# A change to a kernel

A Trainium2 kernel in raw Bass. Each change is traced through the code before it is run; then its result is given, and at the end why.

## The inputs

From the reference program:

~~~python
D_MODEL = 1024
BATCH = 1
SEQ = 256
DEPTH = 2
N_A_LAYERS = DEPTH // 2
N_B_LAYERS = DEPTH - N_A_LAYERS
CHUNK = 128
GMLP_WIDTH = 2 * D_MODEL
GMLP_GROUPS = 16
GMLP_GROUP_DIM = GMLP_WIDTH // GMLP_GROUPS
N_HEADS = 16
HEAD_DIM = D_MODEL // N_HEADS
Q_BLOCK = 128
FFN_HIDDEN = -(-8 * D_MODEL // (3 * 256)) * 256
EPS = 1e-6
CHUNK_2 = 64
HEAD_DIM_2 = 64
ROPE_THETA = 10000.0
D_FF = 2816
DSA_Q_BLOCK = 32
A_HEADS = D_MODEL // (4 * HEAD_DIM_2)
A_VDIM = 2 * HEAD_DIM_2
B_HEADS = D_MODEL // (2 * HEAD_DIM_2)
IDX_HEADS = 8
IDX_DIM = 32
TOPK_MAX = 256
C_HEADS = D_MODEL // HEAD_DIM_2
C_LEFT_CHUNKS = 8
MAX_REL = 256
REL_TABLE = MAX_REL + CHUNK_2
MIX_WIDTH = A_HEADS * A_VDIM + B_HEADS * HEAD_DIM_2
EVEN_SIZES = (2 * A_HEADS * HEAD_DIM_2, 2 * A_HEADS * HEAD_DIM_2, A_HEADS * A_VDIM,
              B_HEADS * HEAD_DIM_2, B_HEADS * HEAD_DIM_2, B_HEADS * HEAD_DIM_2,
              IDX_HEADS * IDX_DIM, IDX_DIM, IDX_HEADS)
EVEN_PROJ = sum(EVEN_SIZES)
def setup_inputs(seed=0):
    out = dict(first_inputs(seed))
    for name, value in second_inputs(seed + 1).items():
        if name != "x":
            out[name + "_2"] = value
    return out
def setup_inputs(seed=0):
    import zlib
    import numpy as np
    out = dict(_drawn_inputs(seed))
    spreads = {}
    factors = {'a_b_in': 5.176,
     'a_ln_g': 4.747,
     'a_ln_b': 52.954,
     'kv_ada_b': 2.995,
     'k_norm_g': 4.038,
     'b_q_norm_g': 3.518,
     'even_subln_2': 60.931,
     'odd_rel_bias_2': 5.204,
     'norm_g_2': 2.816}
    for name, (base, spread) in spreads.items():
        noise = np.random.default_rng([zlib.crc32(name.encode()), seed]).standard_normal(out[name].shape)
        drawn = base * np.exp(spread * noise) if base else spread * noise
        out[name] = __import__('jax').numpy.asarray(drawn.astype(out[name].dtype))
    for name, factor in factors.items():
        out[name] = (out[name] * factor).astype(out[name].dtype)
    return out
~~~

## The kernel

This version passes the check below. Parts that the changes do not touch are left out, as marked.

~~~python
from contextlib import ExitStack
import numpy as np
import concourse.bass as bass
from concourse import mybir
F32 = mybir.dt.float32
F32R = mybir.dt.float32r
ALU = mybir.AluOpType
ACT = mybir.ActivationFunctionType
AX_X = mybir.AxisListType.X
D = 1024
T = 256
F = 2816
# ... lines 13 to 22 left out
    def add(name, src, lead, kt, groups, first=0):
# ... lines 24 to 27 left out
        (gs, g0), (us, u0) = gate, up
# ... lines 29 to 71 left out
    out, at = [], 0
# ... lines 73 to 77 left out
def stream():
    main = []
    for name, kt, groups, first in projections():
        for gi, parts in enumerate(groups, first):
# ... lines 82 to 90 left out
    items = [ada[4], ada[0], early[0], ada[5], ada[1], early[1], ada[6], ada[2], early[2], ada[7], ada[3], *late]
# ... lines 92 to 104 left out
    for kind, parts, k0, k, n, tag in items:
# ... lines 106 to 160 left out
        self.sem, self.n, self.at = sem, 0, {}
# ... lines 162 to 179 left out
        signal.at[key] = signal.n
# ... lines 181 to 183 left out
        self.bufs, self.turn, self.place, self.ends, self.before = bufs, 0, {}, {}, {}
# ... lines 185 to 188 left out
        before = self.before[key] = self.ends.get(i)
# ... lines 190 to 196 left out
        self.turn, self.ends = 0, {}
def build(nc, c_d, w_d, col_d, cst_d, x_d, row_d, bs_d, ws_d, rel_d, out_d):
    ctx = ExitStack()
    with ctx:
# ... lines 201 to 208 left out
        at = [0]
# ... lines 210 to 310 left out
        DER = {key: n for n, key in enumerate(["first", "a_out", "dn0", "q", "o"] + [("row", n) for n in ("a_out", "dn0", "o", "dn1")])}
# ... lines 312 to 315 left out
        PLAIN = {"dn1": 0, "dn2": 2, "even_out": 4, "dn3": 6, "dn4": 8, "odd_out": 10}
# ... lines 317 to 338 left out
        pairs = Ring([Pair(0), Pair(1), Pair(2)])
# ... lines 340 to 342 left out
        s_r, t_r, o_r = Ring([bank[2], bank[3]]), Ring([bank[4], bank[5]]), Ring([bank[6], bank[7]])
        rings = [ta, tb, Sb, Pb, PT, rl, pairs, fillp, ixp, misc, s_r, t_r, o_r]
        every, _ = stream()
        items = [it for it in every if it[0] != "rows"]
        row_off = {it[6]: it[1] for it in every if it[0] == "rows"}
        pieces = [i for i, it in enumerate(items) if it[0] == "mm"]
        order = {i: j for j, i in enumerate(pieces)}
        of_group = {}
        for j, i in enumerate(pieces):
            of_group.setdefault(items[i][6], []).append(j)
# ... lines 353 to 359 left out
        s_sc, s_tr, s_pv = signal("scores"), signal("turned"), signal("values")
# ... lines 361 to 364 left out
        s_rs, s_mod, s_x, s_y = signal("rs"), signal("mod"), signal("x_new"), signal("y_scaled")
# ... lines 366 to 368 left out
        for name, gi in of_group:
# ... lines 370 to 373 left out
        def units(kind):
            out = []
            if kind == "even":
                for h in range(4):
                    for qb in range(2):
                        subs = [(aq[r, h, 128 * qb:128 * qb + 128], ak[r, h, 0:128 * (qb + 1)])
                                for r in (slice(0, 64), slice(64, 128))]
                        out.append(dict(u=len(out), h=h, tile=h, qb=qb, nk=128 * (qb + 1), rows=slice(0, 128), subs=subs,
                                        kind="a", last=qb == 1, first=qb == 0))
            qq, kk, heads = {"fox": (qT, kT, 16), "even": (bq, bk, 8), "odd": (oq, ok, 16)}[kind]
            t0 = len(out) // 2
            for pair in range(heads // 2):
                for qb, h in ((qb, h) for qb in range(2) for h in (2 * pair, 2 * pair + 1)):
                    r = slice(64 * (h % 2), 64 * (h % 2) + 64)
                    nk = 128 * (qb + 1)
                    out.append(dict(u=len(out), h=h, tile=t0 + h // 2, qb=qb, nk=nk, rows=r,
                                    subs=[(qq[r, h // 2, 128 * qb:128 * qb + 128], kk[r, h // 2, 0:nk])],
                                    kind={"fox": "f", "even": "b", "odd": "o"}[kind],
                                    last=h % 2 == 1 and qb == 1, first=h % 2 == 0 and qb == 0))
            return out
        class Fill:
            def __init__(self, steps):
                self.steps, self.done = steps, set()
            def step(self):
                said = next(self.steps, "end")
                if said == "end":
                    return False
                if said:
                    self.done.add(said)
                return True
            def until(self, name):
                while name not in self.done:
                    assert self.step(), name
            def finish(self):
                while self.step():
                    pass
        def st_row(kind, u, s):
            n = u["u"] if kind != "even" else 2 * u["u"] + s if u["u"] < 8 else 8 + u["u"]
            return n + {"fox": 0, "even": 32, "odd": 0}[kind]
        def by_pairs(us):
            out = []
            for u in us:
                if out and len(u["subs"]) == 1 and len(out[-1]) == 1 and len(out[-1][0]["subs"]) == 1:
                    out[-1].append(u)
# ... lines 418 to 424 stand in the diff
                    if next(g, "end") == "end":
                        later.remove(g)
                for lag, name in ((3, "turn"), (4, "values"), (2, "normalise"), (1, "exps"), (0, "scores")):
                    if 0 <= i - lag < len(steps):
                        for at_u, at_lag, what in needs:
                            if steps[i - lag][0]["u"] >= at_u and lag == at_lag:
                                fill.until(what)
                        if name in stages:
                            stages[name](steps[i - lag])
                for _ in range(rate(i)):
# ... lines 435 to 440 stand in the diff
                for _ in g:
                    pass
            later.clear()
        def each(work):
            def all_of(step):
# ... lines 446 to 451 stand in the diff
        ODD_NEEDS = [(16, 0, "second"), (16, 4, "own")]
        def fox_rate(i):
            return 2 if i < 5 else 1
        def even_rate(i):
            return 3 if i < 6 else 1
        def odd_rate(i):
            return 2 if i < 7 else 1
        def hf_done(hv, m, c):
            if hv == 14 and c:
                return s_sideact, ("out", m)
            if hv in (1, 2, 5) and c:
                return s_hi, ("h", hv, 7, m)
            return s_y, ("hf", hv, m, c)
        def bank_of(name, g, m):
            ring = fillp if g == 0 and name in ("o", "even_out", "odd_out") else pairs
            return ring.of((name, g)).rows[:, m, :]
        def tensor_program(e):
# ... lines 469 to 471 left out
            def weights(j):
                kind, off, parts, k0, kt, n, tag = items[pieces[j]]
                w_h = wh[j % NW][:, 0:kt * n].rearrange("p (k n) -> p k n", k=kt)
                w_l = low[pieces[j] % NRAW][:, 0:kt * n].rearrange("p (k n) -> p k n", k=kt)
                return w_h, w_l, k0, kt, n
            def group(name, gi, src, end, ring=pairs, between=None):
                js = of_group[(name, gi)]
                pair, before = ring.begin((name, gi), end)
                hi, lo, key = src
                for j in js:
                    if between and j == js[1]:
# ... lines 483 to 485 left out
                    def product(m, k, w, xx, fresh, stop=False):
                        return mm(pair.tiles[:, m, :], w[:, k, m * 128:(m + 1) * 128], xx[:, k0 + k, :],
                                  fresh and j == js[0] and k == 0 and m % 2 == 0, stop)
# ... lines 489 to 491 left out
                    if before and j == js[0]:
                        q.wait_ge(*before)
                    q.wait_ge(s_wh, j)
                    if j == js[-1]:
# ... lines 496 to 521 left out
            def row_products(name, gi, j, k, m, src, ring):
                js = of_group[(name, gi)]
                hi, lo, key = src
                w_h, w_l, k0, kt, n = weights(j)
                out = ring.of((name, gi)).rows[:, m, 0:n]
                at = k0 + k
                cols_ = slice(128 * m, 128 * m + 128)
                q.wait_ge(s_wh, j)
                q.wait_ge(s_hi, key(at, m))
                mm(out, hi[:, at, cols_], w_h[:, k, :], j == js[0] and k == 0, False)
                q.wait_ge(s_wl, j)
                mm(out, hi[:, at, cols_], w_l[:, k, :], False, False)
                q.wait_ge(s_lo, key(at, m))
                last = j == js[-1] and k == kt - 1
                ins = mm(out, lo[:, at, cols_], w_h[:, k, :], False, last)
                if last:
                    q.then_inc(ins, s_mm, (name, gi, m))
                    if m == 1:
                        s_mm.at["piece", j] = s_mm.at[name, gi, "end"] = s_mm.n
                elif m == 1 and k == kt - 1:
                    q.then_inc(ins, s_mm, ("piece", j))
            def first_rows(name, gi, m, src):
                js = of_group[(name, gi)]
                hi, lo, key = src
                cols_ = slice(128 * m, 128 * m + 128)
                for j in js:
                    w_h, w_l, k0, kt, n = weights(j)
                    out = pairs.of((name, gi)).rows[:, m, 0:n]
                    for k in range(kt):
                        q.wait_ge(s_wh, j)
                        q.wait_ge(s_hi, key(k0 + k, m))
                        mm(out, hi[:, k0 + k, cols_], w_h[:, k, :], j == js[0] and k == 0, False)
                        q.wait_ge(s_wl, j)
                        ins = mm(out, hi[:, k0 + k, cols_], w_l[:, k, :], False, False)
                for j in js:
                    w_h, w_l, k0, kt, n = weights(j)
                    out = pairs.of((name, gi)).rows[:, m, 0:n]
                    for k in range(kt):
                        q.wait_ge(s_lo, key(k0 + k, m))
                        ins = mm(out, lo[:, k0 + k, cols_], w_h[:, k, :], False, j == js[-1] and k == kt - 1)
                    if j == js[-1]:
# ... lines 563 to 567 left out
            def row_begin(name, gi, end, ring=pairs):
                pair, before = ring.begin((name, gi), end)
                if before:
                    q.wait_ge(*before)
            def row_group(name, gi, src, end, ring=pairs, between=None, upto=None):
                js = of_group[(name, gi)]
                row_begin(name, gi, end, ring)
                for j in js[:upto]:
                    if between and j == js[1]:
                        between()
                    kt = items[pieces[j]][4]
                    if j == js[-1]:
                        for m in range(2):
                            for k in range(kt):
                                row_products(name, gi, j, k, m, src, ring)
                            yield
                    else:
                        for k in range(kt):
                            for m in range(2):
                                row_products(name, gi, j, k, m, src, ring)
# ... lines 588 to 590 left out
                    pass
            def whole(*args, **kw):
# ... lines 593 to 599 stand in the diff
                    for j in js:
# ... lines 601 to 607 stand in the diff
                        work()
            def h(v):
                return hh, hl, lambda k, m: ("h", v, k, m)
# ... lines 611 to 628 left out
            def turning(name, m, c):
                def work():
                    o = NORMS[name]
                    if o["early"]:
                        turn_h(o["hv"], m, c, xs, (s_x, ("xs", name, m, c)))
# ... lines 634 to 644 stand in the diff
                src = h(NORMS[name]["hv"])
                if NORMS[name]["early"]:
# ... lines 647 to 650 left out
                else:
                    tile_by_tile(to, gi, of_group[(to, gi)], src, {5: both[:1], 6: both[1:]})
            def out_groups(name, src, after_first=None):
                rows(name, 0, src, (s_y, (name, 0, 1)), between=after_first)
                rows(name, 1, src, (s_y, (name, 1, 1)), upto=-2)
                tail(name, src)
# ... lines 657 to 715 left out
                small_tiles(key, ring, C("bd64"), ta.of((key,)), lambda n: (2 * n, 2 * n + 1), (s_root, key))
            def rope(key, kind, nt, ring):
# ... lines 718 to 723 stand in the diff
                        q.wait_ge(*what)
                    subs = [(u, s) for u in step for s in range(len(u["subs"]))]
                    for u, s in subs:
                        b, before = s_r.begin((kind, "s", u["u"], s), (s_red, (kind, u["u"], s)))
                        if before:
                            q.wait_ge(*before)
                    for u, s in subs:
                        l, r = u["subs"][s]
                        ins = mm(s_r.of((kind, "s", u["u"], s))[:, 0:u["nk"]], l, r, True, not extra)
                        if not extra:
                            q.then_inc(ins, s_sc, (kind, u["u"], s))
                    if extra:
                        for u, s in subs:
                            nk, h = u["nk"], u["h"]
                            rr = slice(32 * (h % 4), 32 * (h % 4) + 32)
                            ins = mm(s_r.of((kind, "s", u["u"], s))[:, 0:nk], dL[rr, 128 * u["qb"]:128 * u["qb"] + 128],
                                     dR[rr, h // 4, 0:nk], False, True)
                            q.then_inc(ins, s_sc, (kind, u["u"], s))
                def turn(u):
                    b, before = t_r.begin((kind, "t", u["u"]), (s_pt, (kind, u["u"])))
# ... lines 744 to 751 left out
                def values(step):
                    tile, qb = step[0]["tile"], step[0]["qb"]
                    if step[0]["first"]:
                        b, before = o_r.begin((kind, "o", tile), (s_side, (kind, "o", tile)))
                        if kind == "even" and tile >= 4:
                            o_r.ends[o_r.place[kind, "o", tile]] = (s_lo, ("h", 8, tile, 1))
                        if before:
                            q.wait_ge(*before)
                    b = o_r.of((kind, "o", tile))
# ... lines 761 to 764 left out
                    for kb in range(qb + 1):
                        for u in step:
                            p = PT.of((kind, u["u"]))
# ... lines 768 to 774 stand in the diff
                head_norm("q1", t_r)
                yield "second"
                yield from group("gate1", 0, h(3), (s_gate, ("gate", 1)), fillp)
                yield "own"
                steps = row_group("o", 0, h(4), (s_y, ("o", 0, 1)), fillp)
                for _ in range(4):
                    next(steps)
                    yield
                for _ in range(40):
                    yield
                yield from steps
            def even_fill():
                for g in range(2):
                    yield from group("bqk", g, h(7), (s_sq, (("rope", "bqk", g),)), fillp)
                    yield
                    yield
                    rope(("rope", "bqk", g), "64", 4, t_r)
                yield "b"
                yield from row_group("bv", 0, h(7), (s_sideact, ("v", "bv", 1)), fillp)
                yield "bv"
                for _ in range(4):
                    yield
                yield
                for n in range(2):
                    b, before = t_r.begin(("oa", n), (s_root, ("oa", n)))
                    q.wait_ge(*before)
                    q.wait_ge(s_sq, ("oa",))
# ... lines 802 to 805 left out
                yield
                steps = row_group("even_out", 0, h(8), (s_y, ("even_out", 0, 1)), fillp)
                for _ in range(4):
                    next(steps)
                    yield
                for _ in range(40):
                    yield
                yield from steps
            def odd_fill():
                yield from group("oq", 1, h(11), (s_side, ("oq", 1)), fillp)
                yield
                yield
                yield from group("ok", 1, h(11), (s_side, ("ok", 1)), fillp)
                yield "second"
                yield from row_group("ov", 1, h(11), (s_sideact, ("v", "ov1", 1)), fillp)
                for _ in range(3):
                    yield
                yield "own"
                steps = row_group("odd_out", 0, h(12), (s_y, ("odd_out", 0, 1)), fillp)
                for _ in range(4):
                    next(steps)
                    yield
                for _ in range(40):
                    yield
                yield from steps
            def into_attention():
                fillp.ends[0] = pairs.ends.get(0)
                for i in range(2):
                    s_r.ends[i], t_r.ends[i], o_r.ends[i] = pairs.ends.get(1), pairs.ends.get(2), misc.ends.get(i)
                pairs.ends.clear()
                misc.ends.clear()
            def cross(out_of):
                for ring in out_of:
                    for before in ring.ends.values():
# ... lines 840 to 847 stand in the diff
                row_begin("a_v", g, (s_side, ("a_v", g)))
            for g in range(3):
                for k in range(4):
                    for m in range(2):
                        row_products("a_v", g, of_group[("a_v", g)][0], k, m, h(0), pairs)
            for g in range(3):
                for m in range(2):
                    for k in range(4):
                        row_products("a_v", g, of_group[("a_v", g)][1], k, m, h(0), pairs)
# ... lines 857 to 867 left out
            for n in range(4):
                p, before = pairs.begin(("sp", n), (s_side, ("spt", n)))
# ... lines 870 to 890 left out
            row_begin("kv_v", 1, (s_sideact, ("vv", 1)))
            tile_by_tile("kv_v", 1, of_group[("kv_v", 1)], h(2), {6: [lambda: head_norm("kv_k1")]})
# ... lines 893 to 896 left out
            attention("fox", units("fox"), fill, fox_rate, FOX_NEEDS,
                      lambda u: ((lambda kb: vv[:, kb, 64 * u["h"]:64 * u["h"] + 64]), [(s_sideact, ("vv", 1))]),
                      lambda u: [(s_side, ("qk", "q" if u["u"] < 16 else "q1")), (s_side, "dR")], True)
            end_attention("fox")
            gain_row("o")
            fill.finish()
            pairs.ends[0] = fillp.ends.pop(0, pairs.ends[0])
            b, before = misc.begin("lam", (s_sideact, "lam"))
# ... lines 905 to 912 stand in the diff
            head("dn2", "av", 0, (s_sideact, ("v", "av", 1)))
            rs_row("dn2")
# ... lines 915 to 934 left out
            for n in range(2):
                ixp.bufs[n], ixp.ends[n] = pairs.begin(("ix", n), (s_sideact, ("rl", 0, 5 + 2 * n)))
            steps = group("aqk", 1, h(7), (s_sq, (("rope", "aqk", 1),)))
            for qb, jj, n in ((1, 0, 2), (1, 1, 2), (0, 0, 2), (0, 1, 2)):
                index_scores(qb, jj)
                for _ in range(n):
                    next(steps)
# ... lines 942 to 946 left out
            for n in range(4):
                fill.step()
                if n == 1:
                    rope(("rope", "aqk", 1), "64", 4, t_r)
            attention("even", units("even"), fill, even_rate, EVEN_NEEDS,
                      lambda u: ((lambda kb: av[:, kb, 128 * u["h"]:128 * u["h"] + 128]), [(s_sideact, ("v", "av", 1))])
                      if u["kind"] == "a" else
                      ((lambda kb: bv[:, kb, 64 * u["h"]:64 * u["h"] + 64]), [(s_sideact, ("v", "bv", 1))]),
                      lambda u: [(s_side, ("rope", "aqk", 1))] if u["kind"] == "a" else [(s_side, ("rope", "bqk", 1))])
# ... lines 956 to 963 stand in the diff
            head("dn4", "ov", 0, (s_sideact, ("v", "ov0", 1)))
            rs_row("dn4")
# ... lines 966 to 971 left out
            attention("odd", units("odd"), fill, odd_rate, ODD_NEEDS,
                      lambda u: ((lambda kb: ov[:, kb, 64 * u["h"]:64 * u["h"] + 64]), [(s_sideact, ("v", "ov%d" % (u["u"] // 16), 1))]),
                      lambda u: [(s_side, ("oq", u["u"] // 16)), (s_side, ("ok", u["u"] // 16))])
# ... lines 975 to 982 stand in the diff
        class Ahead:
            def __init__(self, make):
                self.make, self.item, self.part, self.used, self.limit = make, 0, 0, 0, len(pieces)
            def upto(self, j):
                while self.item <= pieces[min(j, len(pieces) - 1)] and self.item < len(items):
                    self.rest()
            def rest(self):
                if self.part:
                    while self.part:
# ... lines 992 to 995 left out
            def quarter(self):
                i = self.item
                parts = 2 if items[i][0] == "ada" else 4
# ... lines 999 to 1001 left out
            def nibble(self):
                i = self.item
                if i == len(items):
                    return
                before = i - NRAW
                landed = before < 0 or items[before][0] == "ada" or order[before] < self.used
                if landed and (items[i][0] == "ada" or order[i] < min(self.used + NW, self.limit)):
                    self.quarter()
            def group(self, name, gi, between=None, ahead=NW, upto=None):
                for n, j in enumerate(of_group[(name, gi)][:upto]):
                    if between and n == 1:
                        between()
                    self.upto(j + (ahead if n == 0 else NW) - 1)
                    self.used = j + 1
            def next(self, name, n):
                self.upto(of_group[(name, 1)][-1] + n)
            def first(self, name, gi):
# ... lines 1019 to 1024 stand in the diff
                js = of_group[(name, gi)]
                for j in js:
                    self.upto(j)
                    kt, n = items[pieces[j]][4:6]
                    for _ in range(kt if j != js[-1] else n // 128 if mode == "T" else 2):
                        yield
                    self.used = j + 1
        def taken(i):
            return (s_mm, ("piece", order[i])) if items[i][0] == "mm" else (s_ada, i)
        def scalar_program(e):
            q = Queue(e)
            def make(i, part, parts):
                if items[i][0] == "ada":
                    return
                j, (kt, n) = order[i], items[i][4:6]
# ... lines 1040 to 1062 left out
            def first_h(tiles):
                for m in tiles:
                    s = tb.of(("h", 0, m - m % 2))
                    q.wait_ge(s_y, ("h", 0, m))
# ... lines 1067 to 1105 left out
            def shifted_hi(name, m, c):
# ... lines 1107 to 1110 left out
                if c:
                    q.wait_ge(s_y, ("hf", hv, m, c))
# ... lines 1113 to 1152 left out
            def gain_row(name, before):
                for c in range(2):
                    q.wait_ge(s_aux, ("row", name, c))
                    if before:
                        q.wait_ge(s_y, (before, 1, 1))
# ... lines 1158 to 1165 left out
            def out_groups(name, after_first=None):
                ahead.group(name, 0, between=after_first)
                y_first(name)
                ahead.tail(name)
                boundary(name)
            def ffn(f, name, before=None):
                t, dn = str(f), "dn" + str(f)
                scaled = not NORMS[name]["early"]
                for i in range(6):
# ... lines 1175 to 1183 left out
                    for m in range(2):
                        q.wait_ge(s_mm, (*gate, m))
                        kw = {}
                        if scaled:
                            q.wait_ge(s_rs, (name, "x", m))
                            kw = dict(scale=sums(name, m, RX))
                        q.then_inc(e.activation(a[:, m, 0:128 * nt], pairs.of(gate).rows[:, m, 0:128 * nt], ACT.Silu, **kw),
# ... lines 1191 to 1197 left out
            def head_squares(key, ring=pairs):
# ... lines 1199 to 1215 left out
            def rope_copy(name, gi, end, ring=pairs):
# ... lines 1217 to 1221 left out
            def scaled_rows(key, dst, name, gi, rc, ring=pairs):
# ... lines 1223 to 1232 left out
            def attention(kind, us, fill, rate, needs, split):
                later = []
                def exps(u):
# ... lines 1236 to 1244 left out
                def turn(u):
# ... lines 1246 to 1250 left out
                    q.then_inc(e.activation(pt[:, 0:u["nk"]], t_r.of((kind, "t", u["u"]))[:, 0:u["nk"]], ACT.Copy), s_pt, key)
                def values(u):
                    if u["last"]:
# ... lines 1254 to 1260 stand in the diff
                q.then_inc(e.activation(hh[:, tile, :], src, ACT.Copy), s_hi, ("h", hv, tile, 1))
                s_hi.at["h", hv, tile, 0] = s_hi.n
# ... lines 1263 to 1269 left out
            def split_even(u):
                yield
                if u["tile"] >= 4:
                    tile_hi(8, u["tile"], o_r.of(("even", "o", u["tile"]))[:, 0:T], (s_pv, ("even", u["u"])))
# ... lines 1274 to 1276 left out
            def out_steps(name):
                steps = ahead.steps(name, 0, "N")
                for _ in range(4):
                    next(steps)
                    yield
                for _ in range(40):
                    yield
                yield from steps
            def fox_fill():
                yield from ahead.steps("q1", 0, "T")
                head_squares("q1", fillp)
                yield
                head_roots("q1", t_r)
                yield "second"
                yield from ahead.steps("gate1", 0, "T")
                gate_sigmoid(1, fillp)
                waiting("fox", 4, gT)
                yield "own"
                yield from out_steps("o")
            def even_fill():
                for g in range(2):
                    yield from ahead.steps("bqk", g, "T")
                    rope_copy("bqk", g, (s_side, ("rope", "bqk", g)), fillp)
                    yield
                    yield
                yield "b"
                yield from ahead.steps("bv", 0, "N")
                scaled_rows("bv", bv, "bv", 0, "dn2", fillp)
                yield "bv"
                for _ in range(4):
                    yield
                a, before = ta.begin(("oa",), (s_aux, ("oa", 1)))
                q.wait_ge(*before)
                q.wait_ge(s_side, ("even", "o", 3))
                q.then_inc(e.activation(a[:, :, :], oa[:, :, :], ACT.Square), s_sq, ("oa",))
                yield
                head_roots("oa", t_r, 1.0 / 128)
# ... lines 1314 to 1320 left out
                yield from out_steps("even_out")
            def odd_fill():
                yield from ahead.steps("oq", 1, "T")
                yield
                yield
                yield from ahead.steps("ok", 1, "T")
                yield "second"
                yield from ahead.steps("ov", 1, "N")
# ... lines 1329 to 1331 left out
                waiting("odd", 12, oq)
                yield "own"
                yield from out_steps("odd_out")
# ... lines 1335 to 1340 left out
            ahead.upto(0)
            first_h((0, 1))
            ahead.upto(1)
            first_h((2, 3))
            ahead.upto(3)
# ... lines 1346 to 1353 left out
            for g in range(3):
                ahead.upto(6 + g)
                gelu_v(g)
            ahead.upto(10)
# ... lines 1358 to 1366 left out
            ahead.upto(11)
# ... lines 1368 to 1371 left out
            def gelu_u(g):
# ... lines 1373 to 1377 left out
                for m in range(4):
                    ins = e.activation(a[:, m, :], pairs.of(("a_u", g)).tiles[:, m, :], ACT.Gelu_apprx_tanh,
# ... lines 1380 to 1393 left out
            def values(key, name, gi, dst):
                for m in range(2):
                    q.wait_ge(s_mm, (name, gi, m))
                    q.then_inc(e.activation(dst[:, m, :], pairs.of((name, gi)).rows[:, m, :], ACT.Copy), s_sideact, (key, m))
# ... lines 1398 to 1400 left out
            values(("vv", 0), "kv_v", 0, vv[:, :, 0:512])
# ... lines 1402 to 1481 left out
        def vector_program(e):
# ... lines 1483 to 1517 left out
            def first_h_of(j, acols, ready):
# ... lines 1519 to 1523 left out
                for m in (2 * j, 2 * j + 1):
                    o = s[:, m % 4, :]
                    q.then_inc(stt(o, xT[:, m, :], acols[:, m:m + 1], rsx[:, :], ALU.mult, ALU.mult), s_y, ("h", 0, m))
# ... lines 1527 to 1551 left out
            def h_parts(hv, m, acols, shift):
                for c in range(2):
# ... lines 1554 to 1560 left out
                    if shift is None:
                        q.then_inc(tt(o, b, along(acols[:, k]), ALU.mult), s_y, key)
                    else:
                        q.then_inc(tt(o, b, along(acols[:, k]), ALU.mult), s_side, key)
                        q.wait_ge(s_side, key)
                        q.then_inc(tt(o, o, along(shift[:, k]), ALU.add), s_y, key)
# ... lines 1567 to 1579 left out
            def new_x(name, m):
                over_root((name, "y"), m)
                q.wait_ge(s_rs, (name, "y", m))
                for c in range(2):
                    f = slice(512 * c, 512 * c + 512)
                    q.wait_ge(s_y, (name, c, m))
# ... lines 1586 to 1598 left out
            def shifted(name, m, c):
# ... lines 1600 to 1610 left out
                q.then_inc(ins, s_y, ("hf", hv, m, c))
            def early_boundary(name):
# ... lines 1613 to 1620 left out
                for c in range(2):
                    q.wait_ge(s_y, ("hf", hv, 0, c))
# ... lines 1623 to 1626 left out
                q.wait_ge(s_y, ("hf", hv, 1, 0))
# ... lines 1628 to 1667 left out
            def out_groups(name, after_first=None):
# ... lines 1669 to 1672 left out
                ahead.tail(name)
            def ffn(f, name, gains=None, sec=None):
                t, dn = str(f), "dn" + str(f)
                scaled = not NORMS[name]["early"]
                for i in range(6):
# ... lines 1678 to 1688 left out
                    for m in range(2):
                        q.wait_ge(s_gate, ("gu", f, i, m))
                        q.wait_ge(s_mm, (*up, m))
                        u = pairs.of(up).rows[:, m, 512 - n:512]
# ... lines 1693 to 1701 left out
            def head_scale(key, gcol, dst, ring=pairs):
# ... lines 1703 to 1724 left out
            def attention(kind, us, fill, rate, needs, mask, split):
                later = []
                def scores(u):
                    for s in range(len(u["subs"])):
# ... lines 1729 to 1737 left out
                        b = s_r.of((kind, "s", u["u"], s))
# ... lines 1739 to 1743 left out
                def normalise(step):
# ... lines 1745 to 1764 left out
                def values(u):
                    if u["last"]:
# ... lines 1767 to 1773 stand in the diff
                s_lo.at["h", hv, tile, 0] = s_lo.n
            def split_fox(u):
                tile = u["tile"]
                yield
                q.wait_ge(s_pv, ("fox", u["u"]))
                q.wait_ge(s_gate, ("gate", tile // 4))
                q.then_inc(tt(gT[:, tile, :], o_r.of(("fox", "o", tile))[:, 0:T], gT[:, tile, :], ALU.mult), s_side, ("fox", "o", tile))
# ... lines 1781 to 1784 left out
            def split_even(u):
                tile = u["tile"]
                b = o_r.of(("even", "o", tile))
                yield
                if tile < 4:
                    q.wait_ge(s_pv, ("even", u["u"]))
                    q.then_inc(e.tensor_copy(oa[:, tile, :], b[:, 0:T]), s_side, ("even", "o", tile))
# ... lines 1792 to 1794 left out
            def split_odd(u):
                tile = u["tile"]
                yield
                q.wait_ge(s_pv, ("odd", u["u"]))
                q.then_inc(e.tensor_copy(oq[:, tile, :], o_r.of(("odd", "o", tile))[:, 0:T]), s_side, ("odd", "o", tile))
# ... lines 1800 to 1803 left out
            def out_steps(name):
                steps = ahead.steps(name, 0, "N")
                for _ in range(4):
                    next(steps)
                    yield
                for _ in range(40):
                    yield
                yield from steps
            def fox_fill():
                yield from ahead.steps("q1", 0, "T")
# ... lines 1814 to 1817 left out
                yield from ahead.steps("gate1", 0, "T")
# ... lines 1819 to 1822 left out
                yield from out_steps("o")
# ... lines 1824 to 1834 left out
            def even_fill():
                for g, dst, scale in ((0, bq, 0.125), (1, bk, 1.0)):
                    steps = ahead.steps("bqk", g, "T")
                    for i in range(8):
                        next(steps)
# ... lines 1840 to 1846 left out
                    rope("bqk", g, "64", 4, dst[:, :, :], scale, t_r)
# ... lines 1848 to 1853 left out
                    q.then_inc(e.tensor_scalar(o, o, BIG, None, ALU.subtract), s_side, ("sel", qb))
                yield "b"
                yield from ahead.steps("bv", 0, "N")
                ahead.limit = of_group[("even_out", 0)][-1] + 1
                yield "bv"
                for _ in range(4):
                    yield
                tb.begin(("oa",), (s_side, "oa"))
                yield
                yield
                q.wait_ge(s_sideact, ("hn", "oa"))
                q.wait_ge(s_side, "sub8")
# ... lines 1866 to 1872 left out
                yield from out_steps("even_out")
# ... lines 1874 to 1881 left out
            def odd_fill():
                yield from ahead.steps("oq", 1, "T")
# ... lines 1884 to 1886 left out
                yield from ahead.steps("ok", 1, "T")
                odd_k(1, fillp)
                yield "second"
                yield from ahead.steps("ov", 1, "N")
# ... lines 1891 to 1895 left out
                yield from out_steps("odd_out")
# ... lines 1897 to 1915 left out
            ahead.upto(5)
# ... lines 1917 to 1926 left out
            def with_bias(g):
                s, before = tb.begin(("a_v", g), (s_sideact, ("gelu_v", g)))
                q.wait_ge(*before)
                for m in range(2):
                    q.wait_ge(s_mm, ("a_v", g, m))
                    ins = tt(tokens2(s)[:, m, :], pairs.of(("a_v", g)).rows[:, m, :], binr[:, 512 * g:512 * g + 512], ALU.add)
# ... lines 1933 to 1937 left out
            ahead.upto(6)
            with_bias(1)
            ahead.upto(7)
            with_bias(2)
            ahead.upto(9)
# ... lines 1943 to 1948 left out
            ahead.upto(10)
# ... lines 1950 to 1954 left out
            ahead.upto(12)
# ... lines 1956 to 1988 left out
            q.then_inc(e.tensor_scalar(lf[0][:, :], pairs.of(("kv_f", 0)).tiles[:, 0, :], colat("b_f"), None, ALU.add), s_side, "lf")
# ... lines 1990 to 2114 left out
        def sync_program(e):
# ... lines 2116 to 2125 left out
            for m in range(2):
                t = slice(128 * m, 128 * m + 128)
                q.wait_ge(s_y, ("hf", 14, m, 0))
# ... lines 2129 to 2132 left out
        def pool_program(e):
# ... lines 2134 to 2137 left out
            first = pieces[of_group[("a_v", 0)][1]]
            q.wait_ge(s_raw[first % NRAW], first // NRAW)
# ... lines 2140 to 2147 left out
            def gain_row(name, before):
                q.wait_ge(s_y, (before, 1, 1))
# ... lines 2150 to 2165 left out
        s_out.at = {"all": 64}
        s_gain.at = {name: 16 * (n + 1) for n, name in enumerate(name for name in NORMS if "row" in NORMS[name])}
# ... lines 2168 to 2189 left out
def pack_stream(inputs):
    items, total = stream()
    out = np.empty((total,), np.float32)
    for kind, off, parts, k0, kt, n, tag in items:
        blocks = []
        for src, lead, g in parts:
# ... lines 2196 to 2250 left out
~~~

## The check

Each version is built for the chip and then run in the instruction-level simulator with its race detector on. The run must end, and the outputs must be finite and agree with the reference within bounds. A version can fail by a data race, a semaphore race, a deadlock, NaN or inf, wrong values, a read of memory that it has not written, or a refusal by the build. The simulator fills memory that was never written with NaN and refuses most reads of bytes that still belong to an earlier tile. The race detector takes semaphore waits and drains, with what follows from them, as order. Queue order serves between TensorE's matmuls and transposes, except in the row-tile case below; on another engine it does not order a compute instruction's write after an earlier compute instruction's read, whatever the distance. It also counts as data races, when nothing orders them, two engines on one PSUM bank and 32-partition quadrant, reads included; two matmuls from different row tiles of one tiling mode into one bank and quadrant; and two Pool instructions in which different Q7 cores both read or both write the same 16 partitions, the cores being counted from each operand's start partition. A wait on an engine's compute instruction covers its earlier compute instructions. Most reads of SBUF or PSUM bytes last written under another tensor's name are refused, padding included.

## Change 1, to the kernel above

~~~diff
--- before.py
+++ after.py
@@ -418,7 +418,7 @@
                 else:
                     out.append([u])
             return out
-        def attend(us, stages, fill, rate, needs, later, nibble=lambda: None):
+        def attend(us, stages, fill, rate, needs, later, last, nibble=lambda: None):
             steps = by_pairs(us)
             for i in range(len(steps) + 4):
                 for g in later[:]:
@@ -435,6 +435,8 @@
                     nibble()
                     if not fill.step():
                         break
+                if i >= len(steps):
+                    next(last, None)
                 for _ in range(NIBBLES[us[-1]["kind"]]):
                     nibble()
             for g in later[:]:
@@ -446,6 +448,7 @@
                 for u in step:
                     work(u)
             return all_of
+        OUT_OF = {"fox": ("o", 4), "even": ("even_out", 8), "odd": ("odd_out", 12)}
         NIBBLES = {"f": 2, "b": 1, "o": 1}
         FOX_NEEDS = [(16, 0, "second"), (16, 4, "own")]
         EVEN_NEEDS = [(8, 0, "b"), (8, 4, "bv")]
@@ -593,7 +596,7 @@
                 run(group(*args, **kw))
             def rows(*args, **kw):
                 run(row_group(*args, **kw))
-            def tile_by_tile(name, gi, js, src, at=()):
+            def tile_by_tile(name, gi, js, src, at=(), done=0):
                 at = dict(at)
                 n = 0
                 for m in range(2):
@@ -601,7 +604,8 @@
                         for k in range(items[pieces[j]][4]):
                             for work in at.pop(n, ()):
                                 work()
-                            row_products(name, gi, j, k, m, src, pairs)
+                            if n >= done:
+                                row_products(name, gi, j, k, m, src, pairs)
                             n += 1
                 for step in sorted(at):
                     for work in at[step]:
@@ -634,11 +638,11 @@
                     else:
                         turn_h(o["hv"] or 14, m, c, x, (s_x, (name, m, c)))
                 return work
-            def tail(name, src):
+            def tail(name, src, done=0):
                 js = of_group[(name, 1)][-2:]
                 n = sum(items[pieces[j]][4] for j in js)
                 first, then = (2 * n, 2 * n + 1) if NORMS[name]["early"] else (n + 5, n + 6)
-                tile_by_tile(name, 1, js, src, {first: [turning(name, 0, 0)], then: [turning(name, 0, 1)]})
+                tile_by_tile(name, 1, js, src, {first: [turning(name, 0, 0)], then: [turning(name, 0, 1)]}, done)
             def head(name, to, gi, end):
                 row_begin(to, gi, end)
                 both = [turning(name, 1, c) for c in range(2)]
@@ -718,6 +722,15 @@
                 q.wait_ge(s_sq, (key,))
                 small_tiles(key, ring, C("rot" + kind), ta.of((key,)),
                             lambda n: tuple(range(2 * n, min(nt, 2 * n + 2))), (s_side, key))
+            def out_early(kind):
+                name, hv = OUT_OF[kind]
+                cross((s_r,))
+                pairs.turn = 1
+                row_begin(name, 1, (s_y, (name, 1, 1)))
+                j = of_group[(name, 1)][0]
+                for k in range(items[pieces[j]][4]):
+                    row_products(name, 1, j, k, 0, h(hv), pairs)
+                    yield
             def attention(kind, us, fill, rate, needs, vt, ready, extra=False):
                 def scores(step):
                     for what in ready(step[0]):
@@ -768,7 +781,7 @@
                             ins = mm(b[u["rows"], 128 * qb:128 * qb + 128], vt(u)[0](kb), p[:, 128 * kb:128 * kb + 128], kb == 0, kb == qb)
                             if kb == qb:
                                 q.then_inc(ins, s_pv, (kind, u["u"]))
-                attend(us, dict(scores=scores, turn=each(turn), values=values), fill, rate, needs, [])
+                attend(us, dict(scores=scores, turn=each(turn), values=values), fill, rate, needs, [], out_early(kind))
             def fox_fill():
                 yield from group("q1", 0, h(3), (s_side, ("qk", "q1")), fillp)
                 yield
@@ -840,8 +853,7 @@
                         q.wait_ge(*before)
                     ring.ends.clear()
             def end_attention(name):
-                cross((s_r, t_r, o_r))
-                pairs.turn = 1
+                cross((t_r, o_r))
                 pairs.ends[0] = fillp.ends.pop(0)
             stats("x0")
             for g in range(3):
@@ -905,8 +917,7 @@
             q.wait_ge(*before)
             q.wait_ge(s_side, "prod")
             q.then_inc(mm(b[:, 0:2], ones[0:64, :], prod, True, True), s_aux, "lam")
-            row_begin("o", 1, (s_y, ("o", 1, 1)))
-            tail("o", h(4))
+            tail("o", h(4), 4)
             ffn(1, "o")
             ffn(2, "dn1")
             pairs.turn += 1
@@ -956,8 +967,7 @@
             end_attention("even")
             fill.finish()
             pairs.ends[0] = fillp.ends.pop(0, pairs.ends[0])
-            row_begin("even_out", 1, (s_y, ("even_out", 1, 1)))
-            tail("even_out", h(8))
+            tail("even_out", h(8), 4)
             ffn(3, "even_out")
             ffn(4, "dn3")
             pairs.turn += 1
@@ -975,8 +985,7 @@
             end_attention("odd")
             fill.finish()
             pairs.ends[0] = fillp.ends.pop(0, pairs.ends[0])
-            row_begin("odd_out", 1, (s_y, ("odd_out", 1, 1)))
-            tail("odd_out", h(12))
+            tail("odd_out", h(12), 4)
             ffn(5, "odd_out")
             for c in range(2):
                 turning("dn5", 1, c)()
@@ -1019,6 +1028,9 @@
                 js = of_group[(name, gi)]
                 self.upto(js[0] + NW - 1)
                 self.used = js[-1] + 1
+            def out_early(self, kind):
+                self.upto(of_group[(OUT_OF[kind][0], 1)][0])
+                yield
             def tail(self, name):
                 self.upto(of_group[(name, 1)][-1] + 2)
             def steps(self, name, gi, mode):
@@ -1254,7 +1266,7 @@
                         g = split(u)
                         next(g)
                         later.append(g)
-                attend(us, dict(exps=each(exps), turn=each(turn), values=each(values)), fill, rate, needs, later, ahead.nibble)
+                attend(us, dict(exps=each(exps), turn=each(turn), values=each(values)), fill, rate, needs, later, ahead.out_early(kind), ahead.nibble)
             def tile_hi(hv, tile, src, ready):
                 q.wait_ge(s_mm, last_mm(H_FREE[hv]))
                 q.wait_ge(*ready)
@@ -1767,7 +1779,7 @@
                         g = split(u)
                         next(g)
                         later.append(g)
-                attend(us, dict(scores=each(scores), normalise=normalise, values=each(values)), fill, rate, needs, later, ahead.nibble)
+                attend(us, dict(scores=each(scores), normalise=normalise, values=each(values)), fill, rate, needs, later, ahead.out_early(kind), ahead.nibble)
             def lo_of(hv, tile, src):
                 q.wait_ge(s_hi, ("h", hv, tile, 1))
                 q.then_inc(tt(hl[:, tile, :], src, hh[:, tile, :], ALU.subtract), s_lo, ("h", hv, tile, 1))
~~~

### Trace

1. Hunks in order.
- `attend` gains `last`, and when `i >= len(steps)` it calls `next(last, None)` after the fill steps.
- `OUT_OF` maps each kind to its output projection and h version.
- `tile_by_tile` and `tail` gain `done`, which skips the first products.
- Tensor `out_early` does `cross((s_r,))`, sets `pairs.turn = 1`, runs `row_begin(name, 1, ...)`, then yields after each m=0 product of the first piece.
- `end_attention` drops `s_r` and the turn. The three `row_begin` calls after attention go, and `tail(..., 4)` takes their place.
- `Ahead.out_early` runs `upto` to that first piece, on ScalarE and VectorE.

2. Banks. `s_r` is `bank[2], bank[3]`. `into_attention` hands `pairs.ends.get(1)` to both `s_r` slots, so `Pair(1)` is the same pair of banks. With `pairs.turn = 1`, the early group begins there. `pairs.ends.clear()` left no end for that slot, so the order must come from `cross((s_r,))`, which waits on every `s_red` end. Is any score still to be written? Scores run at lag 0, so the last are issued at i = len(steps)-1, before the first `next(last)`. No later `s_r.begin` appears in the loop. Banks 4 to 7, still used by turns and values, are crossed in `end_attention`. This closes.

3. Skipped products. `tail` uses `of_group[(name, 1)][-2:]` and walks m, then j, then k. The old code ran only `row_begin` and `tail` for this group, so it has two pieces and `[0]` is the first. If kt is 4, n = 0..3 are m=0, first piece, k = 0..3. Four trips have i >= len(steps), so `next` runs four times and issues k = 0..3, matching `done=4`. The start flag falls on `j == js[0] and k == 0` in the early trip, and m=1 sets its own in the tail. No product is lost or doubled.

4. Weights. Each product waits `s_wh` and `s_wl` for j. ScalarE and VectorE call `upto` for that piece at i = len(steps). The old `tail` already ran `upto(last + 2)`, further ahead than this. The raw-slot lines are left out; nothing printed shows a new cycle through them.

5. Activations, fox and odd. `row_products` waits `q.wait_ge(s_hi, key(at, m))` and the matching `s_lo`, for tiles 0..3. Fox has 32 units in 16 pair steps, tile p at steps 2p and 2p+1. At i=16, values at lag 4 reach step 12, so tiles 0..3 were issued earlier. `"own"` is forced at lag 4 for unit 16, by i=12, before which gate1 (fox) or ov group 1 (odd) was issued. The tensor work these splits need is already ahead in the queue. These two close, subject to the left-out body of `waiting`.

6. Activations, even. h(8) tiles 4..7 come from `split_even`, while tiles 0..3 take another path. `split_even` copies `oa` for tile < 4, then the fill runs the head norm: ScalarE `Square`, tensor `t_r.begin(("oa", n), (s_root, ("oa", n)))` with `q.wait_ge(s_sq, ("oa",))`, ScalarE `head_roots("oa", t_r, 1.0 / 128)`, then VectorE waits `s_sideact, ("hn", "oa")` and `"sub8"`. So h(8) tiles 0..3 depend on a small TensorE product inside `even_fill`. Is that product queued before the first early product?

7. Tensor `even_fill` steps. `bqk` takes 8 yields a group (VectorE's copy runs `for i in range(8): next(steps)`), plus two: 10, then 20 after both groups. `"b"` is 21. `bv` follows `Ahead.steps` in mode N: 4 for the first piece and 2 for the last, so 22 to 27. `"bv"` is 28. Four yields make 32, and the bare yield 33. The `oa` products are issued only on the 34th call to `step`.

8. Calls made. Before attention, `for n in range(4): fill.step()` gives 4. The even kind has 8 two-sub units (single steps) and 16 one-sub units (8 pairs), so len(steps) = 16. `even_rate` is 3 for i = 0..5: 4 + 18 = 22. It is 1 from i=6: 28 after i=11, 32 after i=15, 33 after i=16. `until("b")` at i=8 finds 21 passed, and `until("bv")` at i=12 finds 28 just passed. Neither adds a step. The tight fit at `"bv"` supports the starting count of 4.

9. At i=16 the tensor program has done 33 steps, then runs `if i >= len(steps): next(last, None)`. This issues the early `even_out` product with its wait on `s_hi` for `("h", 8, 0, 0)`. The `oa` product comes on call 34, at i=17, behind that wait in the same queue. The Trainium skill gives each engine one instruction stream of its own, and TensorE's reordering covers only weight loads pulled ahead of matmuls, not a later product passing a blocked wait.

10. Can that wait be met another way? `s_hi` is a running count, and tiles 4..7 of version 8 increment it too, from `tile_hi(8, ...)`. Tile 4 belongs to steps 8 and 9, whose values are at i=13. If those increments precede tiles 0..3 in ScalarE order, the recorded count for tile 0 lies above them. The ScalarE fill issues `Square` on step 33 and `head_roots` on step 34, which needs the tensor `oa` result, so ScalarE stalls there as well. VectorE waits for `("hn", "oa")`. Each of the three waits on TensorE, and TensorE waits on them. In the old order `tail("even_out", h(8))` came after `fill.finish()`, with the `oa` product already queued.

11. The limit of this count: lines 942 to 946, where the fill is made, are left out, as are the yields inside `group` and after a k in `row_group`. An extra fill step there would bring call 34 to i=16, before `next(last)`, and the cycle would vanish. The printed calls leave the count one short.

12. Remaining places. `pairs.ends[0] = fillp.ends.pop(0)` is unaffected by the earlier begin, which holds slot 1. The turn after `row_begin` is the same as before. The early writes go to bank 2 while turns and values use 4 to 7, so no bank clash appears.

13. Weighing: fox and odd read tiles already queued. Even waits for tiles 0..3 of h(8) before the tensor queue holds the `oa` reduction that makes them, and on the printed count this holds on every schedule. The forecast is a hang in the even attention. The chance of a pass lies in the unprinted fill steps.

Verdict before the run: it deadlocks (chance of passing: 24 in 100).

### Result

The version deadlocked.

~~~text
DeadlockException: Deadlock detected!
simulate(): machine quiescent with 13 timeline(s) still parked — deadlock:
  Core 0: PE waits for ACT, ACT waits for PE.
  Core 0: PE is stuck at I-6139 (Matmult, kernel.py:474): s_x_hi (Sem128) is 118 and must be >= 120. ACT I-11584 (Activation, kernel.py:1273) would add 1, but comes 6 instructions after I-11573, where ACT is stuck; 62 more instructions would add to it.
  Core 0: ACT is stuck at I-11573 (Activation, kernel.py:1263): s_turned (Sem126) is 52 and must be >= 53. PE I-6146 (Matmult, kernel.py:763) would add 1, but comes 4 instructions after I-6139, where PE is stuck; 35 more instructions would add to it.
  Core 0: SP is stuck at I-15784 (DMACopy, kernel.py:2136): s_weights_multiplied (Sem122) is 212 and must be >= 213. PE I-6211 (Matmult, kernel.py:474) would add 1, but comes 62 instructions after I-6139, where PE is stuck; 166 more instructions would add to it.
  Core 0: PL is stuck at I-15328 (DMACopy, kernel.py:2164): s_y_scaled (Sem141) is 52 and must be >= 
~~~

## Trying a fix

Step 9 names the early wait; the ring closes elsewhere. Fox gives 32 turns, so PE's missing 53rd `s_turned` is even unit 20: step 14, turned at i=17. ACT waits there. PE waits for `s_hi` 120 with 118 reached, inside the product that `next(last, None)` issues at i=16. ACT's next increment, in `tile_hi`, follows its blocked turn; likely it is tile 6 (119), with tile 0 of h(8) next (120). Queuing the `oa` products earlier would not be enough: ACT also needs PE's turns of i=17 and 18. A repair can put the even products behind those turns, the `oa` products and the last values. The fourth draining trip does so and stays ahead of `fill.finish()`. Fox got through; odd has its tiles earlier. The message is cut at PL.

~~~diff
--- before.py
+++ after.py
@@ -729,7 +729,11 @@
                 row_begin(name, 1, (s_y, (name, 1, 1)))
                 j = of_group[(name, 1)][0]
+                if kind == "even":
+                    for _ in range(3):
+                        yield
                 for k in range(items[pieces[j]][4]):
                     row_products(name, 1, j, k, 0, h(hv), pairs)
-                    yield
+                    if kind != "even":
+                        yield
             def attention(kind, us, fill, rate, needs, vt, ready, extra=False):
                 def scores(step):
~~~

The fourth `next(last, None)` comes at i=19, after every turn, all values and fill call 36, so ACT can leave its turns and write tiles 0 to 3. All four products then run in that one call, which still matches `done=4`. The risk is in left-out lines: tiles 2 and 3 might be split only behind something PE does later, and the odd part has not yet run with early products. Both seem less likely than a pass. Chance of passing: 77 in 100.

The patched version passed the check.

The pass confirms that the even products can wait for tiles 0 to 3 of h(8) at i=19, and that the fox and odd products run early as changed. It does not show whether i=19 is the first safe trip, nor that the products must stand behind the last values; the message names only the turns. The patch cures the order, though the early even products no longer interleave with the drain's turns and values. That 119 is tile 6 and 120 tile 0 stays a guess at left-out lines. The patched version was not run on a chip.

## Why change 1 failed

Deciding rule, from the Trainium skill's overview, tensor-engine and PSUM pages: each engine has its own stream, ScalarE is strict FIFO, and TensorE pulls only weight loads ahead of matmuls. A blocked product therefore holds back every later turn, and a blocked copy every later `tile_hi`. Before the change, `tail("even_out", h(8))` came after `attention` and `fill.finish()`, so the turns, the values and the `oa` products were all queued ahead of it. The circular wait would hang a chip too.

The trace in hindsight. The forecast was right. Steps 6 to 9 found the blocking wait.

Step 10, "so ScalarE stalls there as well", is false: ScalarE stopped earlier, at the unit 20 turn copy. The trace missed this closing edge. The message closes the cycle on TensorE and ScalarE alone, so "Each of the three waits on TensorE, and TensorE waits on them" says more than it shows. Step 10 also puts the values of steps 8 and 9 both at i=13; at lag 4, those of step 8 are at i=12.

Step 11, "the cycle would vanish", is unsupported: one extra fill step puts the `oa` product at i=16, but ScalarE must still issue tile 0's part, in lines left out.

Steps 4 and 7 rested on left-out lines for pieces and yields. The failing run shows that fox in step 5 did not hang, since TensorE went past all its early `o` products to the even turns. The patched version's pass bears out both fox and odd.

To carry over. When a product is moved earlier in one engine's queue, check that everything producing its operand, including unrelated copies ahead of it in the producer's FIFO, depends on no instruction queued behind that product in its own engine's stream.
